# A change to a kernel

A Trainium2 kernel in Tile for eight cores. Each change is traced through the code before it is run; then its result is given, and at the end why.

## The inputs

From the reference program:

~~~python
D_MODEL = 1024
BATCH = 1
SEQ = 512
DEPTH = 2
N_MIXERS = 2
N_A_LAYERS = (DEPTH + 1) // 2
N_B_LAYERS = DEPTH // 2
SSM_GROUP = 16
SSM_GROUPS = D_MODEL // SSM_GROUP
SSM_STATE = 64
N_DIR = 2
DT_MIN = 1e-3
DT_MAX = 1e-1
CONV_WIDTH = 3
MEM_LEN = 256
XATTN_HEADS = 4
XATTN_HEAD_DIM = D_MODEL // XATTN_HEADS
D_FF = 4 * D_MODEL
EPS = 1e-6
kernel_name = "hybrid_s5_shortconv_encoder"
~~~

The reference program's inputs, by name, type and shape, before any split over the cores:

~~~text
x: bfloat16 [1, 512, 1024]
mem: bfloat16 [1, 256, 1024]
norm_mix: bfloat16 [2, 1024]
norm_xattn: bfloat16 [2, 1024]
norm_mem: bfloat16 [2, 1024]
norm_ffn: bfloat16 [2, 1024]
norm_final: bfloat16 [1024]
a_w_in: bfloat16 [1, 1024, 1024]
a_lambda_re: bfloat16 [1, 2, 64, 64]
a_lambda_im: bfloat16 [1, 2, 64, 64]
a_log_dt: bfloat16 [1, 2, 64]
a_b_re: bfloat16 [1, 2, 64, 64, 16]
a_b_im: bfloat16 [1, 2, 64, 64, 16]
a_c_re: bfloat16 [1, 2, 64, 16, 64]
a_c_im: bfloat16 [1, 2, 64, 16, 64]
a_d: bfloat16 [1, 64, 16]
a_w_glu: bfloat16 [1, 1024, 1024]
a_w_out: bfloat16 [1, 1024, 1024]
b_w_in: bfloat16 [1, 1024, 3072]
b_conv_w: bfloat16 [1, 3, 1024]
b_w_out: bfloat16 [1, 1024, 1024]
x_w_q: bfloat16 [2, 1024, 1024]
x_w_kv: bfloat16 [2, 1024, 2048]
x_w_o: bfloat16 [2, 1024, 1024]
f_w1: bfloat16 [2, 1024, 4096]
f_w2: bfloat16 [2, 4096, 1024]
~~~

## The kernel

This version passes the check below. Parts that the changes do not touch are left out, as marked.

~~~python
import math
from concourse import mybir
from concourse import masks
F32, BF16, F16 = mybir.dt.float32, mybir.dt.bfloat16, mybir.dt.float16
AF = mybir.ActivationFunctionType
OP = mybir.AluOpType
AX = mybir.AxisListType
ALL = ("core_a", "core_b", "hbm")
GROUPS = [list(range(8))]
EPS = 1e-6
MAGIC = 12582912.0
TWO_PI = 6.283185
HALF = 256
def input_shard_spec():
    col = (None, None, ALL)
    ssm = (None, None, ALL, None)
    ssm5 = (None, None, ALL, None, None)
    return {
        "x": col, "a_w_in": col, "a_w_glu": col, "a_w_out": col, "b_w_out": col,
        "x_w_o": col, "f_w1": col, "f_w2": (None, ALL, None),
        "x_w_q": (None, None, ("core_a", "core_b")),
        "a_lambda_re": ssm, "a_lambda_im": ssm, "a_log_dt": col,
# ... lines 23 to 27 left out
def kernel(tc, ins, outs):
# ... lines 29 to 34 left out
    with ExitStack() as st:
        cst = st.enter_context(tc.sbuf_pool(name="cst", bufs=1))
        wp = st.enter_context(tc.sbuf_pool(name="wp", bufs=1))
        wk = st.enter_context(tc.sbuf_pool(name="wk", bufs=2))
# ... lines 39 to 41 left out
        s5 = s5_scope.__enter__()
        def mm(shape=None, dt=F32):
            return pp.tile(shape or [128, 512], dt, name="mm", tag="mm", bufs=4)
        def mk(shape=None, dt=F32):
            return pp.tile(shape or [128, 512], dt, name="mk", tag="mk", bufs=1)
        def tr(shape, dt):
            return pp.tile(shape, dt, name="tr", tag="tr", bufs=2)
        def sm(shape, dt=F32):
            return pp.tile(shape, dt, name="sm", tag="sm", bufs=1)
        dma = nc.sync.dma_start
        V, S, G, T = nc.vector, nc.scalar, nc.gpsimd, nc.tensor
        gate = []
        def later(inst):
            for g in gate:
                tc.add_manual_dep(inst.ins, g.ins.name, mybir.DependencyInfo(
                    mybir.DependencyClass.Sync, mybir.DependencyReason.DATA), reason="load behind the exchange")
        def wload(name, src, n, parts=1):
            t = wp.tile([128, src.shape[0] // 128, n], BF16, name=name)
            v = src.rearrange("(k p) n -> p k n", p=128)
            kk = src.shape[0] // 128 // parts
            for i in range(parts):
                later(dma(out=t[:, i * kk:(i + 1) * kk], in_=v[:, i * kk:(i + 1) * kk]))
            return t
        PRE = S.preload_act_table_set
        PRE("natural_log_exp_and_others")
        xs = s5.tile([128, 4, 128], BF16, name="xs")
        gt = cst.tile([128, 128], BF16, name="gt")
        gt2 = cst.tile([128, 128], BF16, name="gt2")
        ldt = cst.tile([128, 2], BF16, name="ldt")
# ... lines 71 to 79 left out
        br = s5.tile([128, 8, 16], BF16, name="br")
        bi = s5.tile([128, 8, 16], BF16, name="bi")
        cr0 = s5.tile([128, 2, 64], BF16, name="cr0")
        ci0 = s5.tile([128, 2, 64], BF16, name="ci0")
# ... lines 84 to 88 left out
        db = s5.tile([16, 8, 16], BF16, name="db")
# ... lines 90 to 95 left out
        mem = cst.tile([128, 2, 1024], BF16, name="mem")
        w_k, w_v, w_q, w_o, w_1, w_2 = [], [], [], [], [], []
        def load_kv(i):
            w_k.append(wload(f"w_k{i}", ins["x_w_kv"][i][:, bass.ds(head * 256, 256)], 256))
            w_v.append(wload(f"w_v{i}", ins["x_w_kv"][i][:, bass.ds(head * 256 + 1024, 256)], 256))
        def load_layer(i):
            w_q.append(wload(f"w_q{i}", ins["x_w_q"][i], 256))
            w_o.append(wload(f"w_o{i}", ins["x_w_o"][i], 128))
            w_1.append(wload(f"w_1{i}", ins["f_w1"][i], 512, 2))
            w_2.append(wload(f"w_2{i}", ins["f_w2"][i], 1024, 2))
        idf = cst.tile([128, 128], F32, name="idf")
        masks.make_identity(nc, idf[:])
        idb = cst.tile([128, 128], BF16, name="idb")
        V.tensor_copy(idb[:], idf[:])
        idh = cst.tile([128, 128], F16, name="idh")
        V.tensor_copy(idh[:], idf[:])
        oneb = cst.tile([128, 1], BF16, name="oneb")
        V.memset(oneb[:], 1.0)
        epst = cst.tile([128, 1], F32, name="epst")
        V.memset(epst[:], EPS)
        halfpi = cst.tile([128, 1], F32, name="halfpi")
        V.memset(halfpi[:], math.pi / 2)
        E = s5.tile([128, 18], F32, name="E")
# ... lines 119 to 124 left out
        K64 = s5.tile([128, 64], F32, name="K64")
        G.iota(K64[:], [[1, 64]], base=0, **io)
        Z = s5.tile([128, 8, 240], F16, name="Z")
        V.memset(Z[:], 0.0)
        V.tensor_copy(Z[:, :, 112:128], idh[:].rearrange("p (g h) -> p g h", g=8))
        sent = []
        def allgather(stream, src, dst, pattern):
            with tc.collective(replica_groups=GROUPS, shared_outs=[dst], sems=1, stream=stream) as cc:
                (recv,) = cc.sems
                inc = cc.remote_dma_broadcast_einops(dst, src, remote_sem=recv, repeat=pattern)
                sent.append(cc.last_trigger)
                cc.wait_inc(recv, inc, acquire=[dst])
        def alltoall(stream, src, dst, pattern):
            with tc.collective(replica_groups=GROUPS, shared_outs=[dst], sems=1, stream=stream) as cc:
                (recv,) = cc.sems
                inc = cc.remote_dma_broadcast_einops(dst, src, remote_sem=recv, rearrange=pattern)
                sent.append(cc.last_trigger)
                cc.wait_inc(recv, inc, acquire=[dst])
        def partial_ss(h, nb):
            sq = wk.tile([128, nb * 128], BF16, name="sq", tag="sq")
            S.activation(sq[:], h, AF.Square)
            ps = sm([128, nb])
            for b in range(nb):
                T.matmul(ps[:, b:b + 1], sq[:, b * 128:(b + 1) * 128], oneb[:], start=True, stop=True)
            return ps
        def send_norm(half, h, g):
            pay = ex.tile([128, HALF // 2 + 2], F32, name=f"pay{half}", tag=f"pay{half}")
            S.activation(pay[:, 0:HALF // 2].bitcast(F16), h, AF.Copy, scale=g)
            ps = partial_ss(h, 2)
            V.tensor_copy(pay[:, HALF // 2:], ps[:])
            ev = ex.tile([128, 8, HALF // 2 + 2], F32, name=f"ev{half}", tag=f"ev{half}", bufs=1)
            allgather(f"s{half}", pay[:], ev[:], "R p f -> S p R f")
            return ev
        def stats(ssv, nb, power):
            t = wk.tile([128, nb], F32, name="sst", tag="sst", bufs=4)
            V.tensor_reduce(t[:], ssv.rearrange("p r b -> p b r"), axis=AX.X, op=OP.add)
            r = wk.tile([128, nb], F32, name="rst", tag="rst", bufs=4)
            S.activation(r[:], t[:], AF.Ln, scale=1.0 / 1024, bias=epst[:])
            S.activation(r[:], r[:], AF.Exp, scale=power)
            return r
        def rows(r, nb, name, ps=None):
            ps = tr([128, nb, 128], F32) if ps is None else ps
            for b in range(nb):
                T.transpose(ps[:, b, :], r[:, b:b + 1].to_broadcast([128, 128]), idf[:])
            t = wk.tile([128, nb * 128], F32, name=name, tag=name)
            S.activation(t[:], ps[:].rearrange("p b t -> p (b t)"), AF.Copy)
            return t
        def gathered(ps, w, rhs, n=8, col=slice(0, 128)):
            for k in range(n):
                T.matmul(ps, w[:, k, col], rhs(k), start=(k == 0), stop=(k == n - 1))
        ET = mybir.EngineType
        order = tc.manual_schedule(engines={ET.PE, ET.Activation, ET.DVE})
        order.__enter__()
        def gains(src, name, alloc=None):
            gps = (alloc or tr)([128, 128], BF16)
            T.transpose(gps[:], src[:], idb[:])
            t = cst.tile([128, 128], F32, name=name)
            V.tensor_copy(t[:], gps[:])
            return t
# ... lines 184 to 188 left out
        h = [cst.tile([128, HALF], F32, name=f"h{c}") for c in range(2)]
        g_mix = [gc0[:, 32:33], gc0[:, 33:34]]
        evx = []
        xsq = wk.tile([128, 128], BF16, name="xsq", tag="xsq")
        for c in range(2):
            pay = ex.tile([128, HALF // 2 + 2], F32, name=f"pay{c}", tag=f"pay{c}")
# ... lines 195 to 197 left out
        for c in range(2):
            pay = evx[c]
            S.activation(pay[:, 0:HALF // 2].bitcast(F16), xps[:, 2 * c:2 * c + 2, :].rearrange("p b t -> p (b t)"), AF.Copy, scale=g_mix[0])
            ev = ex.tile([128, 8, HALF // 2 + 2], F32, name=f"ev{c}", tag=f"ev{c}", bufs=1)
# ... lines 202 to 209 left out
        b_in = wp.tile([128, 3, 8, 128], BF16, name="b_in")
        for s_ in range(3):
# ... lines 212 to 215 left out
        sc = lambda n, w: s5.tile([128, 8, w], F32, name=n)
        s8 = lambda n: s5.tile([128, 8], F32, name=n)
        dt = s5.tile([128, 8], F32, name="dt")
# ... lines 219 to 226 left out
        alp = s5.tile([128, 8], F32, name="alp")
        tau = s5.tile([128, 8], F32, name="tau")
# ... lines 229 to 232 left out
        ang = s5.tile([128, 8, 18], F32, name="ang")
        rnd = s5.tile([128, 8, 18], F32, name="rnd")
# ... lines 235 to 242 left out
        Cre = s5.tile([128, 8, 16], F16, name="Cre")
        nCim = s5.tile([128, 8, 16], F16, name="nCim")
# ... lines 245 to 247 left out
        aang = s5.tile([128, 8, 18], F32, name="aang")
        S.activation(aang[:], ang[:], AF.Abs)
        S.activation(cosp[:], aang[:], AF.Sin, scale=-TWO_PI, bias=halfpi[:])
        rot = s5.tile([128, 8, 64], F32, name="rot")
        rrd = s5.tile([128, 8, 64], F32, name="rrd")
# ... lines 253 to 255 left out
        sinr = s5.tile([128, 8, 64], F16, name="sinr")
        cosr = s5.tile([128, 8, 64], F16, name="cosr")
# ... lines 258 to 264 left out
        are, aim = [s5.tile([128, 8, 16], F16, name=n) for n in ("are", "aim")]
        ar1, ai1 = s5.tile([128, 8], F32, name="ar1"), s5.tile([128, 8], F32, name="ai1")
# ... lines 267 to 281 left out
        def cmul(eng, o_re, o_im, xr, xi, yr, yi, shape, tag, neg=False, mid=None):
            t = []
            for n in range(2):
                big = s5.tile([128, 2, 5 if len(shape) == 4 else 8] + shape[2:], F16, name=f"{tag}{n}", tag=f"{tag}{n}", bufs=1)[:, :, 0:shape[1]]
                t += [big[:, 0], big[:, 1]]
            eng.tensor_tensor(t[0], xr, yr, op=OP.mult)
            eng.tensor_tensor(t[1], xi, yi, op=OP.mult)
            eng.tensor_tensor(o_re, t[0], t[1], op=OP.add if neg else OP.subtract)
            if mid:
                mid()
            eng.tensor_tensor(t[2], xr, yi, op=OP.mult)
            eng.tensor_tensor(t[3], xi, yr, op=OP.mult)
            eng.tensor_tensor(o_im, t[2], t[3], op=OP.subtract if neg else OP.add)
        Bre = s5.tile([128, 8, 16], F16, name="Bre")
        Bim = s5.tile([128, 8, 16], F16, name="Bim")
# ... lines 297 to 300 left out
        dec = s5.tile([128, 8, 64], F32, name="dec")
# ... lines 302 to 304 left out
        for c in range(2):
            ps = mm()
            gathered(ps[:, 0:HALF], w_in, lambda k: evx[c][:, k, 0:HALF // 2].bitcast(F16))
            psu.append(ps)
        rx = [rows(rs[c], 2, "rb") for c in range(2)]
        usb = s5.tile([128, 8, 64], F16, name="usb")
        def put_u():
            for c in range(2):
                V.tensor_tensor(usb[:, :, c * 32:(c + 1) * 32].rearrange("p j k -> p k j"),
                                psu[c][:, 0:HALF].rearrange("p (k j) -> p k j", j=8),
                                rx[c][:].rearrange("p (k j) -> p k j", j=8), op=OP.mult)
# ... lines 316 to 318 left out
        WTre = s5.tile(sh4, F16, name="WTre")
        WTim = s5.tile(sh4, F16, name="WTim")
        Cr = s5.tile(sh4, F16, name="Cr")
        nCi = s5.tile(sh4, F16, name="nCi")
        for eng, tag, gs in ((G, "pt", slice(5, 8)), (V, "rv", slice(0, 5))):
            cmul(eng, WTre[:, gs], WTim[:, gs], pw(are, 0, gs), pw(aim, 0, gs), vec(Bre, gs), vec(Bim, gs),
                 [128, gs.stop - gs.start, 8, 16], tag, mid=put_u if eng is V else None)
        psU = mm([128, 8, 64])
        for g in range(8):
            for j in range(8):
                T.matmul(psU[:, g, :], Z[:, g, (7 - j) * 16:(7 - j) * 16 + 128], usb[:, j, :], start=(j == 0), stop=(j == 7))
        U = s5.tile([128, 8, 64], F16, name="U")
        V.tensor_copy(U[:], psU[:])
        BZ = s5.tile([128, 2, 2, 8, 16], F16, name="BZ")
        G.memset(BZ[:], 0.0)
        for n, t in enumerate((Bre, Bim)):
            V.tensor_copy(BZ[0:64, 0, n], t[0:64])
            V.tensor_copy(BZ[64:128, 1, n], t[64:128])
        mss = cst.tile([128, 2], F32, name="mss")
        msq = wk.tile([128, 1024], BF16, name="msq", tag="mh", bufs=1)
        for b in range(2):
            S.activation(msq[:], mem[:, b, :], AF.Square, accum_out=mss[:, b:b + 1])
        rm = cst.tile([128, 2], F32, name="rm")
        S.activation(rm[:], mss[:], AF.Ln, scale=1.0 / 1024, bias=epst[:])
        S.activation(rm[:], rm[:], AF.Exp, scale=-0.5)
        Win = []
        for t in (WTre, WTim):
            o = s5.tile([128, 8, 128], F16, name=f"Win{len(Win)}")
            ps = mm([128, 8, 128], F16)
            for g in range(8):
                T.transpose(ps[:, g, :], t[:, g].rearrange("p j h -> p (j h)"), idh[:])
            S.activation(o[:], ps[:], AF.Copy)
            Win.append(o)
        for eng, tag, gs in ((G, "pt", slice(3, 8)), (V, "rv", slice(0, 3))):
            cmul(eng, Cr[:, gs], nCi[:, gs], pw(are, 8, gs), pw(aim, 8, gs), vec(Cre, gs), vec(nCim, gs),
                 [128, gs.stop - gs.start, 8, 16], tag, neg=True)
        w16 = []
        for n in range(2):
# ... lines 357 to 360 left out
            o = s5.tile([128, 8, 64], F16, name=f"w16{n}")
            G.memset(o[:, :, 0:1], 0.0)
            (V.tensor_copy if n else S.copy)(o[:, :, 1:64], ps[:, :, 1:64])
            w16.append(o)
        PRE("gelu_apprx_tanh_and_others")
        s3 = [128, 8, 64]
        ta = lambda n, dt_=F16: s5.tile(s3, dt_, name=n, tag=n, bufs=1)
# ... lines 368 to 378 left out
        V.tensor_tensor_scan(f2(hr), f2(dec), f2(wr), 0.0, op0=OP.mult, op1=OP.add)
        V.tensor_tensor_scan(f2(hi_), f2(dec), f2(wi), 0.0, op0=OP.mult, op1=OP.add)
        sr, si = ta("sr"), ta("si")
        q1, q2, q3_, q4 = ta("p1"), ta("p2"), ta("p3"), ta("p4")
        for gs in (slice(0, 4), slice(4, 8)):
            tt(q1[:, gs], hr[:, gs], cosr[:, gs], op=OP.mult)
            tt(q2[:, gs], hi_[:, gs], sinr[:, gs], op=OP.mult)
            tt(q3_[:, gs], hr[:, gs], sinr[:, gs], op=OP.mult)
            tt(q4[:, gs], hi_[:, gs], cosr[:, gs], op=OP.mult)
            for o_, a_, b_, op_ in ((sr, q1, q2, OP.subtract), (si, q3_, q4, OP.add)):
                tt(o_[0:64, gs], a_[0:64, gs], b_[0:64, gs], op=op_)
                tt(o_[64:128, gs, ::-1], a_[64:128, gs], b_[64:128, gs], op=op_)
        Ssb = s5.tile([16, 8, 240], F16, name="Ssb")
        dg = s5.tile([16, 8, 16], F32, name="dg")
        G.tensor_tensor(dg[:], db[:], idf[0:16, 0:16].unsqueeze(1).to_broadcast([16, 8, 16]), op=OP.mult)
        for g2 in range(4):
            ps = mm([16, 2, 256])
            for gg in range(2):
                g = g2 * 2 + gg
                for r, o, js in ((0, 128, slice(0, 7)), (1, 0, slice(1, 8))):
                    for n, ct in enumerate((Cr, nCi)):
                        T.matmul(ps[:, gg, o:o + 112], BZ[:, r, n, g, :], ct[:, g, js, :].rearrange("p j h -> p (j h)"),
                                 start=(n == 0), stop=(n == 1))
                for n, (bt, ct) in enumerate(((Bre, Cre), (Bim, nCim))):
                    T.matmul(ps[:, gg, 112:128], bt[:, g, :], ct[:, g, :], start=(n == 0), stop=(n == 1))
            S.activation(Ssb[:, 2 * g2:2 * g2 + 2, :], ps[:, :, 0:240], AF.Copy)
            if g2 % 2:
                gs = slice(2 * g2 - 2, 2 * g2 + 2)
                G.tensor_tensor(Ssb[:, gs, 112:128], Ssb[:, gs, 112:128], dg[:, gs], op=OP.add)
        M = s5.tile([128, 8, 128], F16, name="M")
        for g4 in range(2):
            ps = mm([128, 4, 128])
            for j in range(8):
                T.matmul(ps[:], Z[0:16, 0, (7 - j) * 16:(7 - j) * 16 + 128], Ssb[:, g4 * 4:(g4 + 1) * 4, (7 - j) * 16:(7 - j) * 16 + 128], start=(j == 0), stop=(j == 7))
            S.activation(M[:, g4 * 4:(g4 + 1) * 4, :], ps[:], AF.Copy)
        g_mem = [gc[:, 16:24], gc[:, 24:32]]
        g_xat = [gc[:, 34:35], gc[:, 35:36]]
        g_ffn = [gc[:, 36:37], gc[:, 37:38]]
        g_fin = gc[:, 38:39]
        memT = cst.tile([128, 8, 256], BF16, name="memT")
        def mem_transposed():
            for k2 in range(2):
                ps = mk([128, 4, 256], BF16)
                for k in range(4):
                    for b in range(2):
                        T.transpose(ps[:, k, b * 128:(b + 1) * 128], mem[:, b, (k2 * 4 + k) * 128:(k2 * 4 + k + 1) * 128], idb[:])
                S.activation(memT[:, k2 * 4:(k2 + 1) * 4, :], ps[:], AF.Copy)
        mh = ml = None
        def gained(i, ks):
            for k in ks:
                S.activation(mh[:, k, :], memT[:, k, :], AF.Copy, scale=g_mem[i][:, k:k + 1])
                mt_ = wk.tile([128, 256], F32, name="mt_", tag="mt_")
                G.tensor_scalar(mt_[:], memT[:, k, :], g_mem[i][:, k:k + 1], None, op0=OP.mult)
                G.tensor_tensor(ml[:, k, :], mt_[:], mh[:, k, :], op=OP.subtract)
        kv = [tuple(cst.tile([128, 2, 256], F16, name=f"{n}{i}") for n in ("kh", "kl", "vv")) for i in range(2)]
        def kv_pieces(i):
            nonlocal mh, ml
            mh = wk.tile([128, 8, 256], F16, name="mh", tag="mh", bufs=1)
            ml = wk.tile([128, 8, 256], F16, name="ml", tag="ml", bufs=1)
            for ks in (range(0, 4), range(4, 8)):
                gained(i, ks)
                yield
            kh, kl, vv = kv[i]
            for d in range(2):
                ps = mk()
                for n, m_ in enumerate((mh, ml)):
                    for k in range(8):
                        T.matmul(ps[:, 0:256], w_k[i][:, k, d * 128:(d + 1) * 128], m_[:, k, :],
                                 start=(n == 0 and k == 0), stop=(n == 1 and k == 7))
                yield
                kf = wk.tile([128, 256], F32, name="kf", tag="kf")
                V.tensor_tensor(kf[:], ps[:, 0:256], rmb[:], op=OP.mult)
                S.activation(kh[:, d, :], kf[:], AF.Copy)
                G.tensor_tensor(kl[:, d, :], kf[:], kh[:, d, :], op=OP.subtract)
            for b in range(2):
                ps = mk()
                for k in range(8):
                    T.matmul(ps[:, 0:256], mh[:, k, b * 128:(b + 1) * 128], w_v[i][:, k, :], start=(k == 0), stop=(k == 7))
                yield
                S.activation(vv[:, b, :], ps[:, 0:256], AF.Copy, scale=rm[:, b:b + 1])
        fillers = []
        def fill():
            while fillers:
                try:
                    next(fillers[0])
                    return
                except StopIteration:
                    fillers.pop(0)
        mem_transposed()
        rmb = rows(rm, 2, "rmb")
        fillers.append(kv_pieces(0))
        fill()
        fill()
        zT = s5.tile([64, 8, 8, 16], F16, name="zT")
        for g4 in range(2):
            ps = mm([64, 4, 128])
            for gg in range(4):
                g = g4 * 4 + gg
# ... lines 477 to 481 left out
        for j in range(8):
            T.transpose(zps[:, j, :], zT[:, j].rearrange("k g h -> k (g h)"), idh[0:64, 0:64])
        z, evz = [], []
        for c in range(2):
            t = cst.tile([128, HALF], F16, name=f"z{c}")
            V.tensor_copy(t[:].rearrange("p (k j) -> p j k", j=8), zps[:, :, c * 32:(c + 1) * 32])
            z.append(t)
            e = ex.tile([128, 8, HALF], F16, name=f"eg{c}", tag=f"eg{c}")
# ... lines 490 to 494 left out
        for c in range(2):
            ps = mm()
            gathered(ps[:, 0:HALF], w_glu, lambda k: evz[c][:, k, :])
            th = wk.tile([128, HALF], F16, name="th", tag="th")
            S.activation(th[:], ps[:, 0:HALF], AF.Tanh, scale=0.5)
            z2 = ex.tile([128, HALF], F16, name=f"z2{c}", tag=f"pl{c}")
            V.scalar_tensor_tensor(z2[:], th[:], 1.0, z[c][:], op0=OP.add, op1=OP.mult)
            e = ex.tile([128, 8, HALF], F16, name=f"eg{c}", tag=f"eg{c}")
# ... lines 503 to 507 left out
        s5_scope.__exit__(None, None, None)
        wp = st.enter_context(tc.sbuf_pool(name="wp1", bufs=1, reuse_waits="tile"))
        e2 = st.enter_context(tc.sbuf_pool(name="e2", bufs=1, reuse_waits="tile"))
        def xattn_send(i, c):
            pay = e2.tile([128, 2, 65], F32, name=f"qp{c}", tag=f"qp{c}")
            S.activation(pay[:, :, 0:64].bitcast(F16), h[c][:].rearrange("p (e t) -> p e t", e=2), AF.Copy, scale=g_xat[i])
            ps = partial_ss(h[c][:], 2)
            V.tensor_copy(pay[:, :, 64:65], ps[:].unsqueeze(2))
            rep = e2.tile([128, 4, 2, 65], F32, name=f"qr{c}", tag=f"qr{c}", bufs=1)
            V.tensor_copy(rep[:].rearrange("p a e t -> p a (e t)"), pay[:].rearrange("p e t -> p (e t)").unsqueeze(1).to_broadcast([128, 4, 130]))
            ev = e2.tile([128, 8, 65], F32, name=f"qe{c}", tag=f"qe{c}", bufs=1)
            alltoall(f"s{c}", rep[:].rearrange("p a e t -> p (a e) t"), ev[:], "R p S f -> S p R f")
            return ev
        qe = []
        for c in range(2):
            ps = mm()
            gathered(ps[:, 0:HALF], w_out, lambda k: evg[c][:, k, :])
            V.scalar_tensor_tensor(h[c][:], ps[:, 0:HALF], 0.5, h[c][:], op0=OP.mult, op1=OP.add)
            qe.append(xattn_send(0, c))
        fill()
        gate[:] = sent[-1:]
        load_layer(1)
        fillers.append(kv_pieces(1))
        def attention(i, qe, kv):
            kh, kl, vv = kv
            r_, q, sc_, p_, out_ = [], [], [], [], []
            for c in range(2):
                r = stats(qe[c][:, :, 64:65], 1, -0.5)
                r16 = wk.tile([128, 1], F32, name="r16", tag="r16")
                V.tensor_scalar(r16[:], r[:], 1.0 / 16, None, op0=OP.mult)
                r_.append(r16)
            for c in range(2):
                ps = mm([128, 2, 128])
                for d in range(2):
                    for k in range(8):
                        T.matmul(ps[:, d, :], w_q[i][:, k, d * 128:(d + 1) * 128], qe[c][:, k, 0:64].bitcast(F16), start=(k == 0), stop=(k == 7))
                qh = wk.tile([128, 2, 128], F16, name="qh", tag="qh")
                ql = wk.tile([128, 2, 128], F16, name="ql", tag="ql")
                S.activation(qh[:], ps[:], AF.Copy)
                V.tensor_tensor(ql[:], ps[:], qh[:], op=OP.subtract)
                q.append((qh, ql))
            for c in range(2):
                qh, ql = q[c]
                ps = mm()
                n = 0
                for a_, b_ in ((qh, kh), (qh, kl), (ql, kh)):
                    for d in range(2):
                        T.matmul(ps[:, 0:256], a_[:, d, :], b_[:, d, :], start=(n == 0), stop=(n == 5))
                        n += 1
                mx = wk.tile([128, 1], F32, name="mx", tag="mx")
                V.reduce_max(mx[:], ps[:, 0:256], axis=AX.X)
                nm = wk.tile([128, 1], F32, name="nm", tag="nm")
                V.scalar_tensor_tensor(nm[:], mx[:], -1.0, r_[c][:], op0=OP.mult, op1=OP.mult)
                pe = wk.tile([128, 256], F16, name="pe", tag="pe")
                sm_ = wk.tile([128, 1], F32, name="smx", tag="smx")
                S.activation(pe[:], ps[:, 0:256], AF.Exp, scale=r_[c][:], bias=nm[:], accum_out=sm_[:])
                p_.append((pe, sm_))
            fill()
            for c in range(2):
                pe, sm_ = p_[c]
                V.reciprocal(sm_[:], sm_[:])
                pn = wk.tile([128, 256], F16, name="pn", tag="pn")
                V.tensor_scalar(pn[:], pe[:], sm_[:], None, op0=OP.mult)
                pt = tr([128, 2, 128], F16)
                for b in range(2):
                    T.transpose(pt[:, b, :], pn[:, b * 128:(b + 1) * 128], idh[:])
                pts = wk.tile([128, 2, 128], F16, name="pts", tag="pts")
                V.tensor_copy(pts[:], pt[:])
                sc_.append(pts)
            for c in range(2):
                ps = mm([128, 2, 128])
                for d in range(2):
                    for b in range(2):
                        T.matmul(ps[:, d, :], vv[:, b, d * 128:(d + 1) * 128], sc_[c][:, b, :], start=(b == 0), stop=(b == 1))
                o = ex.tile([128, 2, 128], F16, name=f"o{c}", tag=f"pl{c}")
                S.activation(o[:], ps[:], AF.Copy)
                e = ex.tile([128, 8, 2, 128], F16, name=f"eg{c}", tag=f"eg{c}")
                allgather(f"s{c}", o[:].rearrange("p d t -> p (d t)"), e[:].rearrange("p r d t -> p r (d t)"), "R p f -> S p R f")
                out_.append(e)
            return out_
        def xattn_out(i, c, e):
            ps = mm([128, 2, 128])
            for k in range(8):
                T.matmul(ps[:], w_o[i][:, k, :], e[:, (k // 2) * 2:(k // 2) * 2 + 2, k % 2, :], start=(k == 0), stop=(k == 7))
            V.tensor_tensor(h[c][:], ps[:].rearrange("p e t -> p (e t)"), h[c][:], op=OP.add)
        def up(i, c, ev, a, ms):
            for m in ms:
                ps = mm()
                gathered(ps[:, 0:HALF], w_1[i], lambda k: ev[:, k, 0:HALF // 2].bitcast(F16), col=slice(m * 128, (m + 1) * 128))
                rl = wk.tile([128, HALF], F16, name="rl", tag="rl")
                S.activation(rl[:], ps[:, 0:HALF], AF.Relu)
                V.tensor_tensor(a[:, m, :], rl[:], rl[:], op=OP.mult)
        def down(i, c, a):
            part = e2.tile([128, 8, HALF], BF16, name=f"pt{c}", tag=f"pt{c}", bufs=1)
            for f2_ in range(4):
                ps = mm([128, 2, HALF])
                for f in range(2):
                    ft = f2_ * 2 + f
                    for m in range(4):
                        T.matmul(ps[:, f, :], w_2[i][:, m, ft * 128:(ft + 1) * 128], a[:, m, :], start=(m == 0), stop=(m == 3))
                if f2_ % 2:
                    V.tensor_copy(part[:, 2 * f2_:2 * f2_ + 2, :], ps[:])
                else:
                    S.activation(part[:, 2 * f2_:2 * f2_ + 2, :], ps[:], AF.Copy)
            rv = e2.tile([128, 8, HALF], BF16, name=f"rv{c}", tag=f"rv{c}", bufs=1)
            alltoall(f"s{c}", part[:], rv[:], "R p S f -> S p R f")
            return rv
        def mlp_out(c, rv, r2):
            ps = mm()
            for r in range(8):
                T.matmul(ps[:, 0:HALF], idb[:], rv[:, r, :], start=(r == 0), stop=(r == 7))
            t = wk.tile([128, HALF], F32, name="mt", tag="mt")
            V.tensor_tensor(t[:], ps[:, 0:HALF], r2[:], op=OP.mult)
            V.tensor_tensor(h[c][:], t[:], h[c][:], op=OP.add)
        def attn_mlp(i, qe, after):
            oe = attention(i, qe, kv[i])
            fill()
            ev = []
            for c in range(2):
                xattn_out(i, c, oe[c])
                ev.append(send_norm(c, h[c][:], g_ffn[i]))
            fill()
            a = [e2.tile([128, 4, HALF], BF16, name="a", tag="a", bufs=2) for c in range(2)]
            st0 = stats(ev[0][:, :, HALF // 2:], 2, -1.0)
            up(i, 0, ev[0], a[0], range(4))
            st1 = stats(ev[1][:, :, HALF // 2:], 2, -1.0)
            up(i, 1, ev[1], a[1], range(1))
            rv0 = down(i, 0, a[0])
            r20 = rows(st0, 2, "rb")
            up(i, 1, ev[1], a[1], range(1, 4))
            rv1 = down(i, 1, a[1])
            r21 = rows(st1, 2, "rb")
            mlp_out(0, rv0, r20)
            x0 = after(0)
            fill()
            mlp_out(1, rv1, r21)
            return [x0, after(1)]
        evc = attn_mlp(0, qe, lambda c: send_norm(c, h[c][:], g_mix[1]))
        dgw = cst.tile([128, 3, 128], BF16, name="dgw")
        for t_ in range(3):
            G.tensor_scalar(dgw[:, t_, :], idf[:], gc[:, 39 + t_:40 + t_], None, op0=OP.mult)
        zc = cst.tile([128, 514], F16, name="zc")
        G.memset(zc[:, 0:1], 0.0)
        G.memset(zc[:, 513:514], 0.0)
        gcs = []
        for c in range(2):
            stt = [stats(evc[c][:, :, HALF // 2:], 2, pw_) for pw_ in (-1.0, -0.5)]
            pss = []
            for s_ in (2, 0, 1):
                ps = mm()
                gathered(ps[:, 0:HALF], b_in[:, s_], lambda k: evc[c][:, k, 0:HALF // 2].bitcast(F16))
                pss.append(ps)
                if s_ == 2:
                    rw = [rows(stt[n_], 2, nm_) for n_, nm_ in enumerate(("rb", "rc"))]
            vr = wk.tile([128, HALF], F32, name="vr", tag="vr")
            V.tensor_tensor(vr[:], pss[0][:, 0:HALF], rw[0][:], op=OP.mult)
            V.tensor_tensor(zc[:, 1 + c * HALF:1 + (c + 1) * HALF], pss[1][:, 0:HALF], vr[:], op=OP.mult)
            gcc = wk.tile([128, HALF], F32, name="gcc", tag="gcc")
            V.tensor_tensor(gcc[:], pss[2][:, 0:HALF], rw[1][:], op=OP.mult)
            gcs.append(gcc)
        ecv = []
        for c in range(2):
            o = c * HALF
            ps = mm()
            for t_ in range(3):
                T.matmul(ps[:, 0:HALF], dgw[:, t_, :], zc[:, o + t_:o + t_ + HALF], start=(t_ == 0), stop=(t_ == 2))
            zp = ex.tile([128, HALF], F16, name=f"zp{c}", tag=f"pl{c}")
            V.tensor_tensor(zp[:], ps[:, 0:HALF], gcs[c][:], op=OP.mult)
            e = ex.tile([128, 8, HALF], F16, name=f"eg{c}", tag=f"eg{c}")
            allgather(f"s{c}", zp[:], e[:], "R p f -> S p R f")
            ecv.append(e)
        fill()
        fill()
        qe = []
        for c in range(2):
            ps = mm()
            gathered(ps[:, 0:HALF], b_out, lambda k: ecv[c][:, k, :])
            V.tensor_tensor(h[c][:], ps[:, 0:HALF], h[c][:], op=OP.add)
            qe.append(xattn_send(1, c))
        while fillers:
            fill()
        def finish(c):
            hg = wk.tile([128, HALF], F16, name="hg", tag="hg")
            S.activation(hg[:], h[c][:], AF.Copy, scale=g_fin)
            ps = partial_ss(h[c][:], 2)
            pt = tr([128, 2, 128], F16)
            for b in range(2):
                T.transpose(pt[:, b, :], hg[:, b * 128:(b + 1) * 128], idh[:])
            pay = ex.tile([128, HALF // 2 + 2], F32, name=f"pay{c}", tag=f"pay{c}")
            V.tensor_copy(pay[:, 0:HALF // 2].bitcast(F16), pt[:].rearrange("p b f -> p (b f)"))
            V.tensor_copy(pay[:, HALF // 2:], ps[:])
            ev = ex.tile([128, 8, HALF // 2 + 2], F32, name=f"ev{c}", tag=f"ev{c}", bufs=1)
            allgather(f"s{c}", pay[:], ev[:], "R p f -> S p R f")
            r = stats(ev[:, :, HALF // 2:], 2, -0.5)
            ott = e2.tile([128, 2, 8, 128], BF16, name=f"pt{c}", tag=f"pt{c}", bufs=1)
            for b in range(2):
                ot = ott[:, b]
                V.tensor_scalar(ot, ev[:, :, b * 64:(b + 1) * 64].bitcast(F16), r[:, b:b + 1], None, op0=OP.mult)
                t0 = c * HALF + b * 128
                dma(out=out[0, t0:t0 + 128, :], in_=ot.rearrange("p r f -> p (r f)"))
        attn_mlp(1, qe, finish)
        order.__exit__(None, None, None)
~~~

## The check

Each version is built for the chip and then run in the instruction-level simulator with its race detector on. The run must end, and the outputs must be finite and agree with the reference within bounds. A version can fail by a data race, a semaphore race, a deadlock, NaN or inf, wrong values, a read of memory that it has not written, or a refusal by the build. The simulator fills memory that was never written with NaN and refuses most reads of bytes that still belong to an earlier tile. Tile gives a tile its slot at its first write; tiles of one tag take their slots in the order in which the code first writes them, while other ready work may be reordered; a deadlock over slots is found when the kernel is built. The race detector takes semaphore waits and drains, with what follows from them, as order. Queue order serves between TensorE's matmuls and transposes, except in the row-tile case below; on another engine it does not order a compute instruction's write after an earlier compute instruction's read, whatever the distance. It also counts as data races, when nothing orders them, two engines on one PSUM bank and 32-partition quadrant, reads included; two matmuls from different row tiles of one tiling mode into one bank and quadrant; and two Pool instructions in which different Q7 cores both read or both write the same 16 partitions, the cores being counted from each operand's start partition. A wait on an engine's compute instruction covers its earlier compute instructions. Most reads of SBUF or PSUM bytes last written under another tensor's name are refused, padding included.

## Change 1, to the kernel above

~~~diff
--- before.py
+++ after.py
@@ -99,10 +99,20 @@
             w_k.append(wload(f"w_k{i}", ins["x_w_kv"][i][:, bass.ds(head * 256, 256)], 256))
             w_v.append(wload(f"w_v{i}", ins["x_w_kv"][i][:, bass.ds(head * 256 + 1024, 256)], 256))
         def load_layer(i):
+            load_qo(i)
+            load_1(i)
+            load_2(i)
+        def load_qo(i):
             w_q.append(wload(f"w_q{i}", ins["x_w_q"][i], 256))
             w_o.append(wload(f"w_o{i}", ins["x_w_o"][i], 128))
+        def load_1(i):
             w_1.append(wload(f"w_1{i}", ins["f_w1"][i], 512, 2))
+        def load_2(i):
             w_2.append(wload(f"w_2{i}", ins["f_w2"][i], 1024, 2))
+        def warm(n):
+            ps = mk()
+            for _ in range(n):
+                T.matmul(ps[:], idh[:], Zf[:, 0:512], start=True, stop=True)
         idf = cst.tile([128, 128], F32, name="idf")
         masks.make_identity(nc, idf[:])
         idb = cst.tile([128, 128], BF16, name="idb")
@@ -126,6 +136,8 @@
         G.iota(K64[:], [[1, 64]], base=0, **io)
         Z = s5.tile([128, 8, 240], F16, name="Z")
         V.memset(Z[:], 0.0)
+        Zf = cst.tile([128, 512], F16, name="Zf")
+        G.memset(Zf[:], 1.0)
         V.tensor_copy(Z[:, :, 112:128], idh[:].rearrange("p (g h) -> p g h", g=8))
         sent = []
         def allgather(stream, src, dst, pattern):
@@ -149,7 +161,7 @@
             return ps
         def send_norm(half, h, g):
             pay = ex.tile([128, HALF // 2 + 2], F32, name=f"pay{half}", tag=f"pay{half}")
-            S.activation(pay[:, 0:HALF // 2].bitcast(F16), h, AF.Copy, scale=g)
+            V.tensor_scalar(pay[:, 0:HALF // 2].bitcast(F16), h, g, None, op0=OP.mult)
             ps = partial_ss(h, 2)
             V.tensor_copy(pay[:, HALF // 2:], ps[:])
             ev = ex.tile([128, 8, HALF // 2 + 2], F32, name=f"ev{half}", tag=f"ev{half}", bufs=1)
@@ -306,7 +318,25 @@
             ps = mm()
             gathered(ps[:, 0:HALF], w_in, lambda k: evx[c][:, k, 0:HALF // 2].bitcast(F16))
             psu.append(ps)
+        memT = cst.tile([128, 8, 256], BF16, name="memT")
+        memps = []
+        for k2, al in enumerate((mk, mm)):
+            ps = al([128, 4, 256], BF16)
+            for k in range(4):
+                for b in range(2):
+                    T.transpose(ps[:, k, b * 128:(b + 1) * 128], mem[:, b, (k2 * 4 + k) * 128:(k2 * 4 + k + 1) * 128], idb[:])
+            memps.append(ps)
+        def mem_evac(k2):
+            S.activation(memT[:, k2 * 4:(k2 + 1) * 4, :], memps[k2][:], AF.Copy)
         rx = [rows(rs[c], 2, "rb") for c in range(2)]
+        mss = cst.tile([128, 2], F32, name="mss")
+        msq = wk.tile([128, 1024], BF16, name="msq", tag="mh", bufs=1)
+        for b in range(2):
+            S.activation(msq[:], mem[:, b, :], AF.Square, accum_out=mss[:, b:b + 1])
+        rm = cst.tile([128, 2], F32, name="rm")
+        S.activation(rm[:], mss[:], AF.Ln, scale=1.0 / 1024, bias=epst[:])
+        S.activation(rm[:], rm[:], AF.Exp, scale=-0.5)
+        PRE("gelu_apprx_tanh_and_others")
         usb = s5.tile([128, 8, 64], F16, name="usb")
         def put_u():
             for c in range(2):
@@ -323,6 +353,15 @@
         for eng, tag, gs in ((G, "pt", slice(5, 8)), (V, "rv", slice(0, 5))):
             cmul(eng, WTre[:, gs], WTim[:, gs], pw(are, 0, gs), pw(aim, 0, gs), vec(Bre, gs), vec(Bim, gs),
                  [128, gs.stop - gs.start, 8, 16], tag, mid=put_u if eng is V else None)
+        Win = []
+        def win(t):
+            o = s5.tile([128, 8, 128], F16, name=f"Win{len(Win)}")
+            ps = mm([128, 8, 128], F16)
+            for g in range(8):
+                T.transpose(ps[:, g, :], t[:, g].rearrange("p j h -> p (j h)"), idh[:])
+            S.activation(o[:], ps[:], AF.Copy)
+            Win.append(o)
+        win(WTre)
         psU = mm([128, 8, 64])
         for g in range(8):
             for j in range(8):
@@ -334,22 +373,8 @@
         for n, t in enumerate((Bre, Bim)):
             V.tensor_copy(BZ[0:64, 0, n], t[0:64])
             V.tensor_copy(BZ[64:128, 1, n], t[64:128])
-        mss = cst.tile([128, 2], F32, name="mss")
-        msq = wk.tile([128, 1024], BF16, name="msq", tag="mh", bufs=1)
-        for b in range(2):
-            S.activation(msq[:], mem[:, b, :], AF.Square, accum_out=mss[:, b:b + 1])
-        rm = cst.tile([128, 2], F32, name="rm")
-        S.activation(rm[:], mss[:], AF.Ln, scale=1.0 / 1024, bias=epst[:])
-        S.activation(rm[:], rm[:], AF.Exp, scale=-0.5)
-        Win = []
-        for t in (WTre, WTim):
-            o = s5.tile([128, 8, 128], F16, name=f"Win{len(Win)}")
-            ps = mm([128, 8, 128], F16)
-            for g in range(8):
-                T.transpose(ps[:, g, :], t[:, g].rearrange("p j h -> p (j h)"), idh[:])
-            S.activation(o[:], ps[:], AF.Copy)
-            Win.append(o)
-        for eng, tag, gs in ((G, "pt", slice(3, 8)), (V, "rv", slice(0, 3))):
+        win(WTim)
+        for eng, tag, gs in ((G, "pt", slice(2, 5)), (G, "pt", slice(5, 8)), (V, "rv", slice(0, 2))):
             cmul(eng, Cr[:, gs], nCi[:, gs], pw(are, 8, gs), pw(aim, 8, gs), vec(Cre, gs), vec(nCim, gs),
                  [128, gs.stop - gs.start, 8, 16], tag, neg=True)
         w16 = []
@@ -362,7 +387,6 @@
             G.memset(o[:, :, 0:1], 0.0)
             (V.tensor_copy if n else S.copy)(o[:, :, 1:64], ps[:, :, 1:64])
             w16.append(o)
-        PRE("gelu_apprx_tanh_and_others")
         s3 = [128, 8, 64]
         ta = lambda n, dt_=F16: s5.tile(s3, dt_, name=n, tag=n, bufs=1)
         p1, p2, p3, p4 = ta("p1"), ta("p2"), ta("p3"), ta("p4")
@@ -388,56 +412,25 @@
             for o_, a_, b_, op_ in ((sr, q1, q2, OP.subtract), (si, q3_, q4, OP.add)):
                 tt(o_[0:64, gs], a_[0:64, gs], b_[0:64, gs], op=op_)
                 tt(o_[64:128, gs, ::-1], a_[64:128, gs], b_[64:128, gs], op=op_)
-        Ssb = s5.tile([16, 8, 240], F16, name="Ssb")
-        dg = s5.tile([16, 8, 16], F32, name="dg")
-        G.tensor_tensor(dg[:], db[:], idf[0:16, 0:16].unsqueeze(1).to_broadcast([16, 8, 16]), op=OP.mult)
-        for g2 in range(4):
-            ps = mm([16, 2, 256])
-            for gg in range(2):
-                g = g2 * 2 + gg
-                for r, o, js in ((0, 128, slice(0, 7)), (1, 0, slice(1, 8))):
-                    for n, ct in enumerate((Cr, nCi)):
-                        T.matmul(ps[:, gg, o:o + 112], BZ[:, r, n, g, :], ct[:, g, js, :].rearrange("p j h -> p (j h)"),
-                                 start=(n == 0), stop=(n == 1))
-                for n, (bt, ct) in enumerate(((Bre, Cre), (Bim, nCim))):
-                    T.matmul(ps[:, gg, 112:128], bt[:, g, :], ct[:, g, :], start=(n == 0), stop=(n == 1))
-            S.activation(Ssb[:, 2 * g2:2 * g2 + 2, :], ps[:, :, 0:240], AF.Copy)
-            if g2 % 2:
-                gs = slice(2 * g2 - 2, 2 * g2 + 2)
-                G.tensor_tensor(Ssb[:, gs, 112:128], Ssb[:, gs, 112:128], dg[:, gs], op=OP.add)
-        M = s5.tile([128, 8, 128], F16, name="M")
-        for g4 in range(2):
-            ps = mm([128, 4, 128])
-            for j in range(8):
-                T.matmul(ps[:], Z[0:16, 0, (7 - j) * 16:(7 - j) * 16 + 128], Ssb[:, g4 * 4:(g4 + 1) * 4, (7 - j) * 16:(7 - j) * 16 + 128], start=(j == 0), stop=(j == 7))
-            S.activation(M[:, g4 * 4:(g4 + 1) * 4, :], ps[:], AF.Copy)
         g_mem = [gc[:, 16:24], gc[:, 24:32]]
         g_xat = [gc[:, 34:35], gc[:, 35:36]]
         g_ffn = [gc[:, 36:37], gc[:, 37:38]]
         g_fin = gc[:, 38:39]
-        memT = cst.tile([128, 8, 256], BF16, name="memT")
-        def mem_transposed():
-            for k2 in range(2):
-                ps = mk([128, 4, 256], BF16)
-                for k in range(4):
-                    for b in range(2):
-                        T.transpose(ps[:, k, b * 128:(b + 1) * 128], mem[:, b, (k2 * 4 + k) * 128:(k2 * 4 + k + 1) * 128], idb[:])
-                S.activation(memT[:, k2 * 4:(k2 + 1) * 4, :], ps[:], AF.Copy)
         mh = ml = None
-        def gained(i, ks):
+        def gained(i, ks, low=False):
             for k in ks:
                 S.activation(mh[:, k, :], memT[:, k, :], AF.Copy, scale=g_mem[i][:, k:k + 1])
-                mt_ = wk.tile([128, 256], F32, name="mt_", tag="mt_")
-                G.tensor_scalar(mt_[:], memT[:, k, :], g_mem[i][:, k:k + 1], None, op0=OP.mult)
-                G.tensor_tensor(ml[:, k, :], mt_[:], mh[:, k, :], op=OP.subtract)
-        kv = [tuple(cst.tile([128, 2, 256], F16, name=f"{n}{i}") for n in ("kh", "kl", "vv")) for i in range(2)]
-        def kv_pieces(i):
+                if low:
+                    lows(i, (k,))
+        def lows(i, ks):
+            for k in ks:
+                V.scalar_tensor_tensor(ml[:, k, :], memT[:, k, :], g_mem[i][:, k:k + 1], mh[:, k, :], op0=OP.mult, op1=OP.subtract)
+        def new_gained():
             nonlocal mh, ml
             mh = wk.tile([128, 8, 256], F16, name="mh", tag="mh", bufs=1)
             ml = wk.tile([128, 8, 256], F16, name="ml", tag="ml", bufs=1)
-            for ks in (range(0, 4), range(4, 8)):
-                gained(i, ks)
-                yield
+        kv = [tuple(cst.tile([128, 2, 256], F16, name=f"{n}{i}") for n in ("kh", "kl", "vv")) for i in range(2)]
+        def kv_pieces(i):
             kh, kl, vv = kv[i]
             for d in range(2):
                 ps = mk()
@@ -464,11 +457,41 @@
                     return
                 except StopIteration:
                     fillers.pop(0)
-        mem_transposed()
+        new_gained()
+        def side(n):
+            if n < 2:
+                mem_evac(n)
+            else:
+                gained(0, range(2 * n - 4, 2 * n - 2))
+        Ssb = s5.tile([128, 8, 240], F16, name="Ssb")
+        G.memset(Ssb[32:128], 0.0)
+        G.memset(Ssb[0:32], 0.0)
+        dg = s5.tile([16, 8, 16], F32, name="dg")
+        G.tensor_tensor(dg[:], db[:], idf[0:16, 0:16].unsqueeze(1).to_broadcast([16, 8, 16]), op=OP.mult)
+        for g2 in range(4):
+            ps = mm([16, 2, 256])
+            for gg in range(2):
+                g = g2 * 2 + gg
+                for r, o, js in ((0, 128, slice(0, 7)), (1, 0, slice(1, 8))):
+                    for n, ct in enumerate((Cr, nCi)):
+                        T.matmul(ps[:, gg, o:o + 112], BZ[:, r, n, g, :], ct[:, g, js, :].rearrange("p j h -> p (j h)"),
+                                 start=(n == 0), stop=(n == 1))
+                for n, (bt, ct) in enumerate(((Bre, Cre), (Bim, nCim))):
+                    T.matmul(ps[:, gg, 112:128], bt[:, g, :], ct[:, g, :], start=(n == 0), stop=(n == 1))
+            S.activation(Ssb[0:16, 2 * g2:2 * g2 + 2, :], ps[:, :, 0:240], AF.Copy)
+            side(g2)
+            if g2 % 2:
+                gs = slice(2 * g2 - 2, 2 * g2 + 2)
+                G.tensor_tensor(Ssb[0:16, gs, 112:128], Ssb[0:16, gs, 112:128], dg[:, gs], op=OP.add)
+        M = s5.tile([128, 8, 128], F16, name="M")
+        for g4 in range(2):
+            ps = mm([128, 4, 128])
+            for j in range(8):
+                T.matmul(ps[:], Z[:, 0, (7 - j) * 16:(7 - j) * 16 + 128], Ssb[:, g4 * 4:(g4 + 1) * 4, (7 - j) * 16:(7 - j) * 16 + 128], start=(j == 0), stop=(j == 7))
+            S.activation(M[:, g4 * 4:(g4 + 1) * 4, :], ps[:], AF.Copy)
+            gained(0, range(4 + 2 * g4, 6 + 2 * g4))
         rmb = rows(rm, 2, "rmb")
         fillers.append(kv_pieces(0))
-        fill()
-        fill()
         zT = s5.tile([64, 8, 8, 16], F16, name="zT")
         for g4 in range(2):
             ps = mm([64, 4, 128])
@@ -481,6 +504,7 @@
         zps = tr([128, 8, 64], F16)
         for j in range(8):
             T.transpose(zps[:, j, :], zT[:, j].rearrange("k g h -> k (g h)"), idh[0:64, 0:64])
+        lows(0, range(8))
         z, evz = [], []
         for c in range(2):
             t = cst.tile([128, HALF], F16, name=f"z{c}")
@@ -510,7 +534,7 @@
         e2 = st.enter_context(tc.sbuf_pool(name="e2", bufs=1, reuse_waits="tile"))
         def xattn_send(i, c):
             pay = e2.tile([128, 2, 65], F32, name=f"qp{c}", tag=f"qp{c}")
-            S.activation(pay[:, :, 0:64].bitcast(F16), h[c][:].rearrange("p (e t) -> p e t", e=2), AF.Copy, scale=g_xat[i])
+            V.tensor_scalar(pay[:, :, 0:64].bitcast(F16), h[c][:].rearrange("p (e t) -> p e t", e=2), g_xat[i], None, op0=OP.mult)
             ps = partial_ss(h[c][:], 2)
             V.tensor_copy(pay[:, :, 64:65], ps[:].unsqueeze(2))
             rep = e2.tile([128, 4, 2, 65], F32, name=f"qr{c}", tag=f"qr{c}", bufs=1)
@@ -518,6 +542,8 @@
             ev = e2.tile([128, 8, 65], F32, name=f"qe{c}", tag=f"qe{c}", bufs=1)
             alltoall(f"s{c}", rep[:].rearrange("p a e t -> p (a e) t"), ev[:], "R p S f -> S p R f")
             return ev
+        gate[:] = sent[-1:]
+        load_qo(1)
         qe = []
         for c in range(2):
             ps = mm()
@@ -526,8 +552,7 @@
             qe.append(xattn_send(0, c))
         fill()
         gate[:] = sent[-1:]
-        load_layer(1)
-        fillers.append(kv_pieces(1))
+        load_1(1)
         def attention(i, qe, kv):
             kh, kl, vv = kv
             r_, q, sc_, p_, out_ = [], [], [], [], []
@@ -562,7 +587,7 @@
                 sm_ = wk.tile([128, 1], F32, name="smx", tag="smx")
                 S.activation(pe[:], ps[:, 0:256], AF.Exp, scale=r_[c][:], bias=nm[:], accum_out=sm_[:])
                 p_.append((pe, sm_))
-            fill()
+            warm(4)
             for c in range(2):
                 pe, sm_ = p_[c]
                 V.reciprocal(sm_[:], sm_[:])
@@ -590,16 +615,20 @@
             for k in range(8):
                 T.matmul(ps[:], w_o[i][:, k, :], e[:, (k // 2) * 2:(k // 2) * 2 + 2, k % 2, :], start=(k == 0), stop=(k == 7))
             V.tensor_tensor(h[c][:], ps[:].rearrange("p e t -> p (e t)"), h[c][:], op=OP.add)
-        def up(i, c, ev, a, ms):
+        def up(i, c, ev, a, ms, extra=None):
             for m in ms:
+                if extra and c == 0:
+                    extra(m)
                 ps = mm()
                 gathered(ps[:, 0:HALF], w_1[i], lambda k: ev[:, k, 0:HALF // 2].bitcast(F16), col=slice(m * 128, (m + 1) * 128))
                 rl = wk.tile([128, HALF], F16, name="rl", tag="rl")
                 S.activation(rl[:], ps[:, 0:HALF], AF.Relu)
                 V.tensor_tensor(a[:, m, :], rl[:], rl[:], op=OP.mult)
-        def down(i, c, a):
+        def down(i, c, a, mid=None):
             part = e2.tile([128, 8, HALF], BF16, name=f"pt{c}", tag=f"pt{c}", bufs=1)
             for f2_ in range(4):
+                if f2_ == 1 and mid:
+                    mid()
                 ps = mm([128, 2, HALF])
                 for f in range(2):
                     ft = f2_ * 2 + f
@@ -619,52 +648,68 @@
             t = wk.tile([128, HALF], F32, name="mt", tag="mt")
             V.tensor_tensor(t[:], ps[:, 0:HALF], r2[:], op=OP.mult)
             V.tensor_tensor(h[c][:], t[:], h[c][:], op=OP.add)
-        def attn_mlp(i, qe, after):
+        def attn_mlp(i, qe, after, between=None, extra=None):
             oe = attention(i, qe, kv[i])
-            fill()
+            warm(5)
             ev = []
             for c in range(2):
                 xattn_out(i, c, oe[c])
                 ev.append(send_norm(c, h[c][:], g_ffn[i]))
-            fill()
+            if i == 0:
+                gate[:] = sent[-1:]
+                load_2(1)
+                new_gained()
+            warm(5)
             a = [e2.tile([128, 4, HALF], BF16, name="a", tag="a", bufs=2) for c in range(2)]
             st0 = stats(ev[0][:, :, HALF // 2:], 2, -1.0)
-            up(i, 0, ev[0], a[0], range(4))
+            up(i, 0, ev[0], a[0], range(4), extra)
             st1 = stats(ev[1][:, :, HALF // 2:], 2, -1.0)
             up(i, 1, ev[1], a[1], range(1))
             rv0 = down(i, 0, a[0])
             r20 = rows(st0, 2, "rb")
-            up(i, 1, ev[1], a[1], range(1, 4))
-            rv1 = down(i, 1, a[1])
+            up(i, 1, ev[1], a[1], range(1, 4), extra)
+            got = []
+            def mid():
+                mlp_out(0, rv0, r20)
+                got.append(after(0))
+            rv1 = down(i, 1, a[1], mid)
             r21 = rows(st1, 2, "rb")
-            mlp_out(0, rv0, r20)
-            x0 = after(0)
-            fill()
+            if between:
+                between(got[0])
             mlp_out(1, rv1, r21)
-            return [x0, after(1)]
-        evc = attn_mlp(0, qe, lambda c: send_norm(c, h[c][:], g_mix[1]))
+            got.append(after(1))
+            return got
+        def extra(m):
+            gained(1, (2 * m, 2 * m + 1), True)
         dgw = cst.tile([128, 3, 128], BF16, name="dgw")
         for t_ in range(3):
             G.tensor_scalar(dgw[:, t_, :], idf[:], gc[:, 39 + t_:40 + t_], None, op0=OP.mult)
         zc = cst.tile([128, 514], F16, name="zc")
         G.memset(zc[:, 0:1], 0.0)
         G.memset(zc[:, 513:514], 0.0)
-        gcs = []
-        for c in range(2):
-            stt = [stats(evc[c][:, :, HALF // 2:], 2, pw_) for pw_ in (-1.0, -0.5)]
-            pss = []
-            for s_ in (2, 0, 1):
+        gcs, pss, rws = [], [[], []], [[], []]
+        def conv_in(c, ev, which):
+            for s_ in which:
                 ps = mm()
-                gathered(ps[:, 0:HALF], b_in[:, s_], lambda k: evc[c][:, k, 0:HALF // 2].bitcast(F16))
-                pss.append(ps)
-                if s_ == 2:
-                    rw = [rows(stt[n_], 2, nm_) for n_, nm_ in enumerate(("rb", "rc"))]
+                gathered(ps[:, 0:HALF], b_in[:, s_], lambda k: ev[:, k, 0:HALF // 2].bitcast(F16))
+                pss[c].append(ps)
+            if not rws[c]:
+                for pw_, nm_ in ((-1.0, "rb"), (-0.5, "rc")):
+                    rws[c].append(rows(stats(ev[:, :, HALF // 2:], 2, pw_), 2, nm_))
+        def conv_z(c):
             vr = wk.tile([128, HALF], F32, name="vr", tag="vr")
-            V.tensor_tensor(vr[:], pss[0][:, 0:HALF], rw[0][:], op=OP.mult)
-            V.tensor_tensor(zc[:, 1 + c * HALF:1 + (c + 1) * HALF], pss[1][:, 0:HALF], vr[:], op=OP.mult)
+            V.tensor_tensor(vr[:], pss[c][0][:, 0:HALF], rws[c][0][:], op=OP.mult)
+            V.tensor_tensor(zc[:, 1 + c * HALF:1 + (c + 1) * HALF], pss[c][1][:, 0:HALF], vr[:], op=OP.mult)
             gcc = wk.tile([128, HALF], F32, name="gcc", tag="gcc")
-            V.tensor_tensor(gcc[:], pss[2][:, 0:HALF], rw[1][:], op=OP.mult)
+            V.tensor_tensor(gcc[:], pss[c][2][:, 0:HALF], rws[c][1][:], op=OP.mult)
             gcs.append(gcc)
+        evc = attn_mlp(0, qe, lambda c: send_norm(c, h[c][:], g_mix[1]), lambda ev: conv_in(0, ev, (2,)), extra)
+        conv_in(0, evc[0], (0, 1))
+        conv_z(0)
+        fillers.append(kv_pieces(1))
+        fill()
+        conv_in(1, evc[1], (2, 0, 1))
+        conv_z(1)
         ecv = []
         for c in range(2):
             o = c * HALF
@@ -677,7 +722,6 @@
             allgather(f"s{c}", zp[:], e[:], "R p f -> S p R f")
             ecv.append(e)
         fill()
-        fill()
         qe = []
         for c in range(2):
             ps = mm()
@@ -686,6 +730,7 @@
             qe.append(xattn_send(1, c))
         while fillers:
             fill()
+        fin = {}
         def finish(c):
             hg = wk.tile([128, HALF], F16, name="hg", tag="hg")
             S.activation(hg[:], h[c][:], AF.Copy, scale=g_fin)
@@ -698,12 +743,21 @@
             V.tensor_copy(pay[:, HALF // 2:], ps[:])
             ev = ex.tile([128, 8, HALF // 2 + 2], F32, name=f"ev{c}", tag=f"ev{c}", bufs=1)
             allgather(f"s{c}", pay[:], ev[:], "R p f -> S p R f")
+            fin[c] = ev
+        def emit(c):
+            ev = fin[c]
             r = stats(ev[:, :, HALF // 2:], 2, -0.5)
             ott = e2.tile([128, 2, 8, 128], BF16, name=f"pt{c}", tag=f"pt{c}", bufs=1)
             for b in range(2):
                 ot = ott[:, b]
-                V.tensor_scalar(ot, ev[:, :, b * 64:(b + 1) * 64].bitcast(F16), r[:, b:b + 1], None, op0=OP.mult)
+                src = ev[:, :, b * 64:(b + 1) * 64].bitcast(F16)
+                if b:
+                    V.tensor_scalar(ot, src, r[:, b:b + 1], None, op0=OP.mult)
+                else:
+                    S.activation(ot, src, AF.Copy, scale=r[:, b:b + 1])
                 t0 = c * HALF + b * 128
                 dma(out=out[0, t0:t0 + 128, :], in_=ot.rearrange("p r f -> p (r f)"))
         attn_mlp(1, qe, finish)
+        emit(0)
+        emit(1)
         order.__exit__(None, None, None)
~~~

### Trace

1. The hunks, in order.
   - Loads: `load_layer` splits in three. `warm(n)` is new on tag `mk`.
   - `Zf` [128,512] F16 is new in `cst`, 1 KiB.
   - `send_norm` scales on VectorE.
   - The `mem` transposes move up into one `mk` and one `mm` tile. `mss`/`rm` and `PRE` move up.
   - `win(WTre)` goes ahead of `psU`. The second `cmul` is split 2:5, 5:8, 0:2.
   - `gained` is split from `lows`, with `new_gained`. `mt_` goes, and `kv_pieces` loses two yields.
   - `Ssb` becomes 128 partitions with two memsets; M contracts over 128.
   - `lows(0)` follows `zps`. `xattn_send` scales on VectorE.
   - `load_qo`, `load_1`, `load_2` for layer 1 are spread out. `warm` replaces `fill`.
   - `up`/`down` gain `extra`/`mid`; `attn_mlp` gains `between`.
   - The convolution becomes `conv_in`/`conv_z`; `finish` is split off from `emit`.

2. `mm` slots (4) in the front part. Does the long-lived `memps[1]` starve the tag? The live tiles are `psu[0]`, `psu[1]`, `memps[1]`, then the `win(WTre)` tile, which makes four. `psU` is fifth and needs a release of a `psu` tile or of the `win(WTre)` tile. `put_u` is the `mid` of the VectorE `cmul`, written before `win`, and it needs only `psu` and `rx`. `rx` uses `tr`. So both `psu` slots free up without PE progress past `win`. `win(WTim)`, the `w16` tiles and each `Ssb` tile then share three slots, since slots come from a free pool rather than in rotation. `memps[1]` is read at `side(1)`, after the `g2=1` copy, which has its own slot. No cycle shows in the printed lines; lines 357-360 and 368-378 are left out.

3. `mk` has one slot. `memps[0]` holds it until `side(0)`, and the next printed `mk` user is `kv_pieces(0)`, filled after M. `warm` could block if a `kv_pieces` tile were pending with its reader later in order. Layer 0 now takes 4 yields, so 5 calls of `next`. The old code needed 7, and two visible fills were removed, so the total drops by two on both sides. The old code had to finish `kv[0]` before `attention(0)` read it, so the new count also suffices. `kv_pieces(1)` is appended after `attn_mlp(0)` returns and drained by `while fillers` before `attn_mlp(1)`. No `warm` call falls between.

4. Who writes `memT`, `mh`, `ml` before they are read? `side(0)` and `side(1)` write `memT` 0:4 and 4:8. `side(2)` gains k 0-1 and `side(3)` k 2-3; the M loop gains 4-5 and 6-7. `lows(0, range(8))` writes all of `ml`. The first `kv_pieces` step reads `ml`; the printed fills come after. Lines 477-481 sit between append and `lows` and are left out, so nothing is assumed of them. `msq` shares tag `mh`, and its two writers and `mss` come before `mh` is first written.

5. Layer 1: `new_gained()` rebinds the names after `kv_pieces(0)` has ended. `up(0, 0, ..., range(4), extra)` calls `extra(0..3)`, giving k (0,1),(2,3),(4,5),(6,7) with `low=True`. The second `up` passes c=1, and `extra and c == 0` skips it. All eight are written once, before `kv_pieces(1)`. The generator reads `mh`, `ml` through the enclosing scope, which still holds these tiles.

6. Is `(memT*g) - mh` the old value? `scalar_tensor_tensor` multiplies, then subtracts `mh`, in FP32 internally per the Trainium skill's VectorE page. Its scalar is [128,1], and both tensors start at partition 0. That is the old `mt_` pair in one instruction.

7. `Ssb`: M now multiplies `Z[:, 0, ...]` by all 128 partitions. `Z` is zero except columns 112:128, which hold `idh`; for g=0 these are identity columns 0:16, so rows 16-127 contribute zero if `Ssb` is finite there. The memsets cover 32:128 and 0:32 before the ScalarE copy into `Ssb[0:16]`, and Tile orders that overwrite. The two memsets write disjoint partitions, so counting Pool cores from each start partition gives no shared group. The later Pool add is on `Ssb[0:16]`, after ScalarE wrote those bytes and so behind the first memset through that wait. A 96-partition operand starting at partition 32 is unusual; the Trainium skill does not say it is refused for a memset, so a small doubt remains.

8. Split `cmul`: the scratch holds 5 groups for four-dimensional shapes; trips use 3, 3, 2. The two Pool trips share `pt0`, `pt1` with one slot, and the second's first write waits for the first's readers, which do not depend on it. Groups 0-7 are all covered.

9. `PRE` moved: `rm`'s Ln and Exp stand before it; printed ScalarE work up to the gelu part is Copy. Values do not depend on the preload, since the back end places a load before any activation needing one, as the skill's ScalarE page states.

10. `mid`: it runs at `f2_ == 1` in `down(i, 1, ...)`. `mlp_out(0)` reads `rv0` and `r20`, both traced earlier. `after(0)` reuses `ev0`, whose readers `up(0)` and `stats` came before. The exchange on `s0` now precedes the alltoall on `s1`, identically on every core, and `part` of c=1 does not need `ev0`. No wait closes a loop.

11. `between`: `got[0]` exists, because `mid` ran. Tag `rb` (2 slots): `r21` and the new row are live, while `r20` was consumed in `mid`. Tag `mm`: one tile held, one for `mlp_out(1)`, then two more for s_ 0 and 1; at most three are held by the convolution. `pss[0]` is ordered 2, 0, 1, as `conv_z` expects. For c=1, `rws[0]` has already been read by `conv_z(0)`.

12. Loads: `wp` is rebound to `wp1` before `load_qo(1)`. Each layer list is appended 0 then 1. `w_2[1]` is written in `attn_mlp(0)`, ahead of its use in layer 1. The gates name triggers already sent, which do not depend on these weights.

13. `emit`: `fin[c]` is set in `finish`, and both calls follow `attn_mlp(1)`. `ott` is 4096 bytes, as is `part` on the same tag, and `part` has been written and sent by then. The ScalarE half (b=0) and VectorE half (b=1) are disjoint, and source and destination are both [128,8,128].

14. `warm` reads `idh` and `Zf`, both written early; 512 FP32 columns is one bank, and nobody reads the result. The new VectorE scales write 256 F16 values into 128 F32 words of `pay` in SBUF.

15. Weighing: no fault was followed to the end. The riskiest new access is M's read of `Ssb` partitions 16-127, closed by `G.memset(Ssb[32:128], 0.0)` and `G.memset(Ssb[0:32], 0.0)`. Residual risk lies in that memset's shape and in slots under the left-out lines. The forecast is a pass.

Verdict before the run: it passes the check (chance of passing: 77 in 100).

### Result

The version was refused by the build.

~~~text
AssertionError: Memset output 0 (Ssb_616) accesses 96 partitions starting at partition 32; an SBUF/PSUM operand of a non-DMA instruction must start at partition 0 (up to 128 partitions), 64 (up to 64) or 32 or 96 (up to 32)
~~~

## Trying a fix

The message names the output `Ssb_616`: 96 partitions starting at partition 32, where at most 32 may be taken. Both numbers come from `G.memset(Ssb[32:128], 0.0)`, since 128 - 32 = 96; change 1 added it when `Ssb` grew from 16 to 128 partitions. Step 7 doubted this shape but let it stand. The repair can write zeros on all 128 partitions before the ScalarE copies into `Ssb[0:16]`, through legal starts. Splitting at 32 and 64 would be legal in shape, but Pool cores are counted from the start partition, so core 0 would write partitions 32-47, which core 2 writes in full-height Pool instructions. One memset from partition 0 avoids both and makes the `Ssb[0:32]` memset redundant. No other printed operand has such a start and height.

~~~diff
--- before.py
+++ after.py
@@ -465,6 +465,5 @@
                 gained(0, range(2 * n - 4, 2 * n - 2))
         Ssb = s5.tile([128, 8, 240], F16, name="Ssb")
-        G.memset(Ssb[32:128], 0.0)
-        G.memset(Ssb[0:32], 0.0)
+        G.memset(Ssb[:], 0.0)
         dg = s5.tile([16, 8, 16], F32, name="dg")
         G.tensor_tensor(dg[:], db[:], idf[0:16, 0:16].unsqueeze(1).to_broadcast([16, 8, 16]), op=OP.mult)
~~~

The memset now starts at partition 0 and covers 128, which is legal, and every row that M contracts over is written. ScalarE and the Pool add on `Ssb[0:16]` still follow it, and no space is added. The build stopped early, so later faults may be hidden: a `fill()` in the left-out lines before `lows(0, range(8))`, the `mk` slot under `warm`, or SBUF space. The counts recounted from printed lines hold, so a pass is likelier. Chance of passing: 77 in 100.

The patched version passed the check.

The run confirms that one Pool memset of all 128 partitions is accepted and that the rest of change 1 passes the check; the patched version was not run on a chip. The patch cures the refusal, zeroes the same bytes and gives up no part of the change. The split at 32 and 64 was never tried. The `fill()` feared in left-out lines was a guess; no such fault appeared. That the counts "recounted from printed lines hold" said too much: for the calls of `kv_pieces(0)` the printed lines do not settle it, since part of the fills must stand in left-out lines.

## Why change 1 failed

The deciding rule comes from the build's message: an SBUF or PSUM operand of a non-DMA instruction may cover up to 128 partitions from 0, up to 64 from 64, and up to 32 from 32 or 96. The other memset, on `Ssb[0:32]`, was legal. Before the change `Ssb` had only 16 partitions and no memset, so the question did not arise.

On a chip. The build refuses this version, so no program exists and nothing reaches a chip.

The trace in hindsight. Step 7 went wrong. It noticed the unusual operand but left it as "a small doubt" without a rule that allows it. Step 15 then counted `G.memset(Ssb[32:128], 0.0)` among the lines that close the riskiest read, though it is the line refused. Step 7 also set the Pool cores of the two memsets only against each other, and not against full-height Pool instructions, in which core 2 and not core 0 writes partitions 32-47.

The printed code gave a hint: the other engine operands printed with a nonzero start partition, such as `BZ[64:128, 1, n]` and `a_[64:128, gs]`, start at 64 with 64 partitions.

Step 10 says of the reordered exchange that "No wait closes a loop"; the patched version keeps that code and passed.

Step 3 undercounts. Besides the two `fill()` calls after the append, the `fill()` inside `attention`, which stood ahead of the reads of `vv`, also became `warm(4)`. Three printed fills are thus gone before those reads, against two fewer calls needed, so the step's argument does not show that the new count suffices. The patched version keeps these calls, and its pass shows that it does.

To carry over. When a change slices a tile by partition for a compute instruction, check start and count against the builder's table: 0 up to 128, 64 up to 64, 32 or 96 up to 32. A region from 32 to 128 does not fit one operand.
